# Start-up modulation phase: one joint accumulation for the late shift and scale parts, column sums moved on the tensor engine, and a shorter log-series recurrence

A Trainium2 kernel in raw Bass, reviewed for correctness before it was run.

## The reference

~~~python
import jax, jax.numpy as jnp
from jax import lax
import numpy as np
D_MODEL = 1024
BATCH = 1
SEQ = 1024
DEPTH = 1
CHUNK = 64
RNN_WIDTH = 1024
RNN_HEADS = 8
RNN_HEAD_DIM = RNN_WIDTH // RNN_HEADS
CONV_WIDTH = 4
LRU_C = 8.0
SGU_WIDTH = 1024
SGU_GROUPS = 8
SGU_GROUP_DIM = SGU_WIDTH // SGU_GROUPS
SGU_BLOCK = 2 * CHUNK
D_FF = 3 * D_MODEL
FFN_CONV_WIDTH = 3
N_BRANCHES = 2
N_MOD = 6
EPS = 1e-6
IN_COLS = 2 * RNN_WIDTH + 2 * SGU_WIDTH + N_BRANCHES * D_MODEL
kernel_name = "hybrid_rglru_sgu_convffn_block"
def _rmsnorm(x, g):
    x32 = x.astype(jnp.float32)
    y = x32 * lax.rsqrt(jnp.mean(x32 * x32, axis=-1, keepdims=True) + EPS)
    return (y * g.astype(jnp.float32)).astype(x.dtype)
def _layernorm(x, g, b):
    x32 = x.astype(jnp.float32)
    mu = jnp.mean(x32, axis=-1, keepdims=True)
    var = jnp.mean(jnp.square(x32 - mu), axis=-1, keepdims=True)
    y = (x32 - mu) * lax.rsqrt(var + EPS)
    return (y * g.astype(jnp.float32) + b.astype(jnp.float32)).astype(x.dtype)
def _modulated_norm(x, g, shift, scale):
    return _rmsnorm(x, g) * (1.0 + scale[:, None, :]) + shift[:, None, :]
def _causal_dwconv(x, w, b):
    k_width = w.shape[0]
    seq = x.shape[1]
    xp = jnp.pad(x, ((0, 0), (k_width - 1, 0), (0, 0)))
    y = b + xp[:, 0:seq, :] * w[0]
    for k in range(1, k_width):
        y = y + xp[:, k:k + seq, :] * w[k]
    return y
def _block_diag(x, w, b):
    bsz, seq, _ = x.shape
    xh = x.reshape(bsz, seq, RNN_HEADS, RNN_HEAD_DIM)
    y = jnp.einsum("bshi,hij->bshj", xh, w)
    return y.reshape(bsz, seq, RNN_WIDTH) + b
def _lin_combine(left, right):
    a_l, u_l = left
    a_r, u_r = right
    return a_l * a_r, a_r * u_l + u_r
def _rg_lru(x, w_a, b_a, w_x, b_x, lam):
    r = jax.nn.sigmoid(_block_diag(x, w_a, b_a).astype(jnp.float32))
    i = jax.nn.sigmoid(_block_diag(x, w_x, b_x).astype(jnp.float32))
    log_a = LRU_C * r * jax.nn.log_sigmoid(lam.astype(jnp.float32))
    a = jnp.exp(log_a)
    mult = jnp.sqrt(-jnp.expm1(2.0 * log_a))
    u = mult * (i * x.astype(jnp.float32))
    _, h = lax.associative_scan(_lin_combine, (a, u), axis=1)
    return h.astype(x.dtype)
def _spatial_gating(u, v, ln_g, ln_b, w_s, b_s):
    bsz, seq, _ = v.shape
    n_blk = seq // SGU_BLOCK
    v = _layernorm(v, ln_g, ln_b)
    vb = v.reshape(bsz, n_blk, SGU_BLOCK, SGU_GROUPS, SGU_GROUP_DIM)
    mask = jnp.tril(jnp.ones((SGU_BLOCK, SGU_BLOCK), dtype=w_s.dtype))
    mixed = jnp.einsum("gts,bnsgd->bntgd", w_s * mask, vb)
    mixed = mixed + jnp.transpose(b_s)[None, None, :, :, None]
    return u * mixed.reshape(bsz, seq, SGU_WIDTH)
def setup_inputs(seed: int = 0) -> dict:
    key = jax.random.key(seed)
    ks = jax.random.split(key, 26)
    def nrm(k, shape, scale):
        return jax.random.normal(k, shape, jnp.float32) * scale
    a_c = jax.random.uniform(ks[12], (DEPTH, RNN_WIDTH), jnp.float32, 0.9, 0.999)
    s = a_c ** (1.0 / LRU_C)
    lru_lambda = jnp.log(s) - jnp.log1p(-s)
    return {
        "x": nrm(ks[0], (BATCH, SEQ, D_MODEL), 1.0),
        "c": nrm(ks[1], (BATCH, D_MODEL), 1.0),
        "w_ada": nrm(ks[2], (DEPTH, D_MODEL, N_MOD * D_MODEL), D_MODEL ** -0.5),
        "b_ada": nrm(ks[3], (DEPTH, N_MOD * D_MODEL), 0.02),
        "norm_mix_g": 1.0 + nrm(ks[4], (DEPTH, D_MODEL), 0.05),
        "w_in": nrm(ks[5], (DEPTH, D_MODEL, IN_COLS), D_MODEL ** -0.5),
        "rnn_conv_w": nrm(ks[6], (DEPTH, CONV_WIDTH, RNN_WIDTH), CONV_WIDTH ** -0.5),
        "rnn_conv_b": nrm(ks[7], (DEPTH, RNN_WIDTH), 0.02),
        "lru_w_a": nrm(ks[8], (DEPTH, RNN_HEADS, RNN_HEAD_DIM, RNN_HEAD_DIM), RNN_HEAD_DIM ** -0.5),
        "lru_b_a": nrm(ks[9], (DEPTH, RNN_WIDTH), 0.02),
        "lru_w_x": nrm(ks[10], (DEPTH, RNN_HEADS, RNN_HEAD_DIM, RNN_HEAD_DIM), RNN_HEAD_DIM ** -0.5),
        "lru_b_x": nrm(ks[11], (DEPTH, RNN_WIDTH), 0.02),
        "lru_lambda": lru_lambda,
        "sgu_ln_g": 1.0 + nrm(ks[13], (DEPTH, SGU_WIDTH), 0.05),
        "sgu_ln_b": nrm(ks[14], (DEPTH, SGU_WIDTH), 0.02),
        "sgu_w_s": nrm(ks[15], (DEPTH, SGU_GROUPS, SGU_BLOCK, SGU_BLOCK), SGU_BLOCK ** -0.5),
        "sgu_b_s": 1.0 + nrm(ks[16], (DEPTH, SGU_GROUPS, SGU_BLOCK), 0.1),
        "w_branch_a": nrm(ks[17], (DEPTH, RNN_WIDTH, D_MODEL), RNN_WIDTH ** -0.5),
        "w_branch_b": nrm(ks[18], (DEPTH, SGU_WIDTH, D_MODEL), SGU_WIDTH ** -0.5),
        "w_out": nrm(ks[19], (DEPTH, D_MODEL, D_MODEL), D_MODEL ** -0.5),
        "norm_ffn_g": 1.0 + nrm(ks[20], (DEPTH, D_MODEL), 0.05),
        "w_up": nrm(ks[21], (DEPTH, D_MODEL, 2 * D_FF), D_MODEL ** -0.5),
        "ffn_conv_w": nrm(ks[22], (DEPTH, FFN_CONV_WIDTH, 2 * D_FF), FFN_CONV_WIDTH ** -0.5),
        "ffn_conv_b": nrm(ks[23], (DEPTH, 2 * D_FF), 0.02),
        "w_down": nrm(ks[24], (DEPTH, D_FF, D_MODEL), D_FF ** -0.5),
        "norm_final_g": 1.0 + nrm(ks[25], (D_MODEL,), 0.05),
    }
def reference(x, c, w_ada, b_ada, norm_mix_g, w_in, rnn_conv_w, rnn_conv_b,
              lru_w_a, lru_b_a, lru_w_x, lru_b_x, lru_lambda,
              sgu_ln_g, sgu_ln_b, sgu_w_s, sgu_b_s,
              w_branch_a, w_branch_b, w_out,
              norm_ffn_g, w_up, ffn_conv_w, ffn_conv_b, w_down, norm_final_g):
    split_idx = [RNN_WIDTH, 2 * RNN_WIDTH, 2 * RNN_WIDTH + SGU_WIDTH,
                 2 * RNN_WIDTH + 2 * SGU_WIDTH, 2 * RNN_WIDTH + 2 * SGU_WIDTH + D_MODEL]
    c_act = jax.nn.silu(c)
    for l in range(DEPTH):
        mod = c_act @ w_ada[l] + b_ada[l]
        shift1, scale1, gate1, shift2, scale2, gate2 = jnp.split(mod, N_MOD, axis=-1)
        h = _modulated_norm(x, norm_mix_g[l], shift1, scale1)
        z = h @ w_in[l]
        xr, gr, zu, zv, ga, gb = jnp.split(z, split_idx, axis=-1)
        xr = _causal_dwconv(xr, rnn_conv_w[l], rnn_conv_b[l])
        y_a = _rg_lru(xr, lru_w_a[l], lru_b_a[l], lru_w_x[l], lru_b_x[l], lru_lambda[l])
        y_a = (y_a * jax.nn.gelu(gr)) @ w_branch_a[l]
        y_b = _spatial_gating(jax.nn.gelu(zu), jax.nn.gelu(zv), sgu_ln_g[l], sgu_ln_b[l],
                              sgu_w_s[l], sgu_b_s[l])
        y_b = y_b @ w_branch_b[l]
        merged = jax.nn.sigmoid(ga) * y_a + jax.nn.sigmoid(gb) * y_b
        x = x + gate1[:, None, :] * (merged @ w_out[l])
        h = _modulated_norm(x, norm_ffn_g[l], shift2, scale2)
        hid = _causal_dwconv(h @ w_up[l], ffn_conv_w[l], ffn_conv_b[l])
        act, val = jnp.split(hid, 2, axis=-1)
        x = x + gate2[:, None, :] * ((jax.nn.gelu(act) * val) @ w_down[l])
    return _rmsnorm(x, norm_final_g)
_drawn_inputs = setup_inputs
def setup_inputs(seed=0):
    import zlib
    import numpy as np
    out = dict(_drawn_inputs(seed))
    spreads = {}
    factors = {'lru_b_a': 38.301,
     'lru_b_x': 8.0,
     'sgu_ln_g': 6.996,
     'sgu_ln_b': 28.588,
     'ffn_conv_b': 6.072,
     'rnn_conv_b': 3.577,
     'sgu_b_s': 3.564,
     'norm_ffn_g': 2.725}
    for name, (base, spread) in spreads.items():
        noise = np.random.default_rng([zlib.crc32(name.encode()), seed]).standard_normal(out[name].shape)
        drawn = base * np.exp(spread * noise) if base else spread * noise
        out[name] = __import__('jax').numpy.asarray(drawn.astype(out[name].dtype))
    for name, factor in factors.items():
        out[name] = (out[name] * factor).astype(out[name].dtype)
    return out
~~~

## The kernel before

This version passed the check below.

Parts that the change does not touch are left out, as marked.

~~~python
from contextlib import ExitStack
import concourse.bass as bass
from concourse import mybir
F32 = mybir.dt.float32
F32R = mybir.dt.float32r
ALU = mybir.AluOpType
ACT = mybir.ActivationFunctionType
AX = mybir.AxisListType.X
P = 128
HALF = 512
EPS = 1e-6
LRU_C = 8.0
def build(nc, a, out):
    _, S, D = a["x"].shape
    KT = D // P
    NB = S // P
    G = a["sgu_w_s"].shape[1]
    FT = a["w_down"].shape[1] // P
    NG = FT // KT
    assert S == 2 * HALF and KT == 8 and G == KT and FT % KT == 0 and a["lru_w_a"].shape[2] == P
    CW = a["rnn_conv_w"].shape[1]
    FW = a["ffn_conv_w"].shape[1]
    ROWS = [
# ... lines 24 to 54 left out
    with ExitStack() as ctx:
        def sem(name):
            return ctx.enter_context(nc.semaphore(name))
        BASE = (nc.sbuf_base + 511) // 512 * 512
        KB = 1024
        TILE = 4 * S
        OFF = {}
# ... lines 62 to 71 left out
        QUAD = 8 * HALF * 4
        KH = KT // 2
        HALF_OP = KH * P * 4
# ... lines 75 to 77 left out
        b11, b21, b22, b12 = (yq[:, i, :, :, :] for i in range(4))
        t1q, t2q, t3q = (quad(n, "H", i * QUAD) for i, n in enumerate(("t1q", "t2q", "t3q")))
        t4q = quad("t4q", "Y", 3 * QUAD)
        t1w, t2w = (place(n, [KH, HALF], F32, "H", i * QUAD + QUAD // 2) for i, n in enumerate(("t1w", "t2w")))
        hq = place("hq", [4, 2, KH, HALF], F32R, "MY")
        h11, h21, h22, h12 = (hq[:, i, :, :, :] for i in range(4))
        v1q, v2q, v3q = (quad(n, "MH", i * QUAD) for i, n in enumerate(("v1q", "v2q", "v3q")))
        v4q = quad("v4q", "MY", 3 * QUAD)
        v1w, v2w, v3w = (place(n, [KH, HALF], F32, "MH", i * QUAD + QUAD // 2) for i, n in enumerate(("v1w", "v2w", "v3w")))
        raw = [place(f"raw{i}", [KH, P], F32, r, o) for i, (r, o) in enumerate(
            [("WRAW", i * HALF_OP) for i in range(4)] + [("T", 0), ("T", HALF_OP)])]
        wop = [place(f"wop{i}", [2, KH, P], F32R, "WSP", 2 * i * HALF_OP) for i in range(4)]
        snap_p1 = place("snap_p1", [HALF], F32, "T", 3 * TILE)
        snap_p5 = place("snap_p5", [HALF], F32, "T", 3 * TILE + 4 * HALF)
        snap_u2 = place("snap_u2", [HALF], F32, "BD")
        snap_u2r = place("snap_u2r", [HALF], F32, "T", 2 * TILE)
        xtok = place("xtok", [NB, D], F32, "Y")
        ada_w = [place(f"ada_w{i}", [KT, HALF], F32, r, o * QUAD) for i, (r, o) in enumerate(
            [("H", 0), ("Y", 3), ("H", 1), ("Y", 2)])]
        x0T = place("x0T", [KT, S], F32, "H", 2 * QUAD)
        tn = place("tn", [KT, S], F32, "X")
        sq0 = place("sq0", [S], F32, "T", 1 * TILE)
        prow = place("prow", [4, P], F32, "T", 2 * TILE)
        diag0 = place("diag0", [NB, P], F32, "T", 3 * TILE)
        mod_row = place("mod_row", [HALF], F32, "T", 2 * TILE + 4 * HALF)
        rbc0 = place("rbc0", [S], F32, "T", 1 * TILE)
        part_acc = [place(f"part_acc{i}", [HALF], F32, r, o + i % 2 * 4 * HALF) for i, (r, o) in enumerate(
            [("WSP", 3 * TILE), ("WSP", 3 * TILE), ("T", 3 * TILE), ("T", 3 * TILE)])]
        xc_split = place("xc_split", [2, S], F32R, "X")
        xc = [place(f"xc{i}", [S], F32, "X", (3 - i) * TILE) for i in range(2)]
        gg = [place(f"gg{i}", [S], F32, "X", (4 + i) * TILE) for i in range(2)]
        th, m2 = (place(n, [S], F32, "X", (6 + i) * TILE) for i, n in enumerate(("th", "m2")))
        la_a = place("la_a", [S], F32, "H", 3 * QUAD)
        ti = [place(f"ti{i}", [S], F32, "H", 3 * QUAD + (1 + i) * TILE) for i in range(2)]
        bd_raw = place("bd_raw", [2, P], F32, "BD")
        bd_split = place("bd_split", [2, 2, P], F32R, "BD", 2 * P * 4)
        vv = place("vv", [KT, S], F32, "X")
        tg = [place(f"tg{i}", [S], F32, "T", (1 + i) * TILE) for i in range(2)]
        ws_raw = place("ws_raw", [G, P], F32, "T", 1 * TILE)
        sbias = place("sbias", [G, P], F32, "H", 3 * QUAD + TILE)
        vhat = place("vhat", [G, P], F32, "H", 3 * QUAD + 2 * TILE)
        wsT = place("wsT", [G, P], F32, "H", 3 * QUAD + 3 * TILE)
        YA_AT = {"b11": ("H", 3), "b22": ("Y", 0), "t1": ("H", 0), "t2": ("H", 1), "t3": ("H", 2), "b21": ("Y", 2), "t4": ("Y", 1)}
        ya_quad = {part: quad(f"ya_{part}", r, o * QUAD) for part, (r, o) in YA_AT.items()}
        ya_raw = {part: place(f"ya_raw_{part}", [KH, HALF], F32, r, o * QUAD + QUAD // 2) for part, (r, o) in YA_AT.items()}
        ya_pair = [place("ya_pair0", [2, S], F32, "T", TILE), place("ya_pair1", [3, S], F32, "H", 3 * QUAD)[:, 0:3:2, :]]
        ma = place("ma", [KH, S], F32, "Y", 3 * QUAD)
        yb_split = [place(f"yb_split{k}", [2, S], F32R, "H", ((3 + k // 2) % 4) * QUAD + k % 2 * 2 * TILE) for k in range(KT)]
        merged_split = place("merged_split", [KT, 2, S], F32R, "MH")
        xT = place("xT", [KT, S], F32, "X")
        mt = place("mt", [S], F32, "T", 3 * TILE)
        to1q, to2q, to3q, to4q = (quad(f"to{i + 1}q", "MY", at * QUAD) for i, at in enumerate((3, 0, 1, 2)))
        to2_last = place("to2_last", [HALF], F32, "T", 3 * TILE)
        snap_o1, snap_o5 = (place(n, [HALF], F32, "T", TILE + i * 4 * HALF) for i, n in enumerate(("snap_o1", "snap_o5")))
        sq_o = place("sq_o", [S], F32, "T", 2 * TILE)
        ada_ring = [place(f"ada_ring{i}", [D], F32, "Y", QUAD + at * TILE) for i, at in enumerate((0, 1, 3))]
        ada_acc = place("ada_acc", [D], F32, "Y", QUAD + 2 * TILE)
        QC = 2 * P
        quarter_ring = [place(f"quarter_ring{i}", [QC], F32, "H", 3 * QUAD + i * 4 * QC) for i in range(4)]
        quarter_acc = place("quarter_acc", [QC], F32, "BD", 2 * KB)
        n22, n12 = (place(n, [KH, HALF], F32, "MH", (i + 1) * QUAD) for i, n in enumerate(("n22", "n12")))
        HID_AT = [("MH", 3 * QUAD), ("MH", 3 * QUAD + QUAD // 2), ("T", TILE), ("MH", 0)]
        hid = [place(f"hid{i}", [2, S], F32R, r, o) for i, (r, o) in enumerate(HID_AT)]
# ... lines 141 to 145 left out
        DK = 2
        D_SIZE = 2 * DK * HALF * 4
        D_AT = [("MY", 0), ("MY", 1), ("MH", 1), ("MH", 2), ("MH", 3), ("MY", 4), ("MY", 5),
                ("MH", 4), ("MH", 5), ("MY", 2), ("MY", 3), ("MY", 6), ("MY", 7), ("MH", 6)]
        D_FREED = (1, 1, 2, 3, 3, 4, 4, 5, 5, 6, 6, 7, 7)
        dq = [place(f"dq{i}", [2, DK, HALF], F32, r, o * D_SIZE) for i, (r, o) in enumerate(D_AT)]
        q = place("q", [S], F32, "T", 3 * TILE)
        sq = place("sq", [S], F32, "MY", 3 * QUAD)
        diag = place("diag", [NB, P], F32, "MY", 3 * QUAD + TILE)
        n11_rows, n21 = place("n11_rows", [KH, S], F32, "MH", 3 * QUAD), place("n21", [KH, HALF], F32, "T", TILE)
        n11 = n11_rows[:, :, 0:HALF]
        qf = place("qf", [S], F32, "MH", QUAD)
        sqf = [place(f"sqf{i}", [HALF], F32, "MH", QUAD + TILE + i * 4 * HALF) for i in range(4)]
        fin = place("fin", [KT, S], F32, "MY")
        otok = place("otok", [NB, D], F32, "MY", 8 * TILE)
# ... lines 161 to 174 left out
        g1h = const("g1h", [KT])
        cact = const("cact", [KT])
        hba = const("hba", [KT])
        hbx = const("hbx", [KT])
        la4 = const("la4", [KT])
        la4n = const("la4n", [KT])
        lt = const("lt", [6, KT])
        rs = const("rs", [KT])
        stats = const("stats", [2, 6])
# ... lines 184 to 194 left out
        XSLOT = (1, 2, 3)
        SCALE_PARTS = (0, 2)
        PE_ROWS = ((0, 1, 2, 4), (3, 4, 5), (), ())
        COPIER = (1, 1, 0, 1, 1, 1, 1, 1)
        ps = [ctx.enter_context(nc.psum_tensor(f"ps{i}", [P, 2, HALF], F32)) for i in range(4)]
# ... lines 200 to 205 left out
        rows_landed = [sem(f"rows_landed{i}") for i in range(2)]
        ada_landed = [[sem(f"ada_landed{p}_{i}") for i in range(2)] for p in range(4)]
        xT_psum, xT_copied = sem("xT_psum"), [sem("xT_copied_act"), sem("xT_copied_dve")]
        x_squared, x_root, x_diag, x_rbc = sem("x_squared"), sem("x_root"), sem("x_diag"), sem("x_rbc")
        vch, silu_t, cact_ready, lam_e, lru_consts = (sem(x) for x in ("vector_step", "silu_t", "cact_ready", "lam_e", "lru_consts"))
        rbc_kept, acc_ready, row_sum, row_ready, cols_ready, s1_ready, shift_ready = (
            sem(x) for x in ("rbc_kept", "acc_ready", "row_sum", "row_ready", "cols_ready", "s1_ready", "shift_ready"))
        tn_ready, norm_hi, norm_lo, spilled = sem("tn_ready"), sem("norm_hi"), sem("norm_lo"), sem("spilled")
        u_made, sum_hi, sum_lo = sem("u_made"), sem("sum_hi"), sem("sum_lo")
# ... lines 215 to 248 left out
        H = [slice(h * HALF, (h + 1) * HALF) for h in range(2)]
        HB = NB // 2
        SEQ = [("G", 0), ("G", 1)] + [("R", m) for m in range(KT)] + [("ZV", i) for i in range(4)]
        SEQ += [("G", g) for g in range(2, KT)] + [(kind, i) for kind in ("ZU", "A", "B", "O") for i in range(4)]
        NF = len(SEQ)
        IN_HI, IN_LO = 2 + 2 * KH, 4
        YA_SUMS = 4 * KH
        O_SUMS, O_PARTS = 2 * YA_SUMS, 8
        O_ORDER = ("t1", "t2", "t1_last", "t2_last", "t3", "t3_last", "t4", "t4_last")
        O_HIGH = ("t1", "t2", "t1_last", "t3", "t2_last", "t3_last", "t4", "t4_last")
        SEQ += [("U", u) for u in range(FT)]
        NP = FT // 2 - 2
        CHUNKS = [(c, c + DK) for c in range(0, NP, DK)]
        SEQ += [("M", 0)] + [("D", (KT // 2) * c + i) for c in range(len(CHUNKS)) for i in range(KT // 2)] + [("L", 0)]
        ENDS = [slice(0, HALF), slice(HALF, HALF + 2 * P), slice(HALF + 2 * P, S)]
        NE = len(ENDS) * KT
        PLAIN = 2
        LATE = (PLAIN + 1, PLAIN + 3)
        ND = KT + KT * len(CHUNKS)
        assert CHUNKS[-1][1] == NP
        AT = {item: pos for pos, item in enumerate(SEQ)}
        BANKS = [(ps[2], ps[1]), (ps[0], ps[3])]
        V_BLOCK = {AT["G", 2 + b] if b < 6 else AT["ZU", b - 6]: b for b in range(NB)}
        ADA_AT = {AT["B", 0]: 2, AT["B", 1]: 3}
        SUMS_AT = {AT["B", 1]: 2, AT["B", 3]: 3}
        QUARTER_AT = {pos: V_BLOCK[pos] for pos in V_BLOCK}
        QUARTERS = 2 * D // QC
        EARLY = KT * QUARTERS
# ... lines 277 to 324 left out
        NU = first_op["U", 0]
        def hid_slot(u):
            return 3 if u == FT - 1 else u % 3
        HI_ORDER = ("b11", "t1", "t2", "t3", "b21", "t4", "b22")
        LO_ORDER = ("b11", "t1", "t3", "b21", "t2", "t4", "b22")
        BLOCK_ORDER = ("b11", "t1", "t2", "b22", "t3", "b21", "t4")
        YA_MADE = tuple(YA_AT)
        PLACE_OF = {"b11": (0, 1), "t1": (0, 2), "b21": (0, 3), "t4": (0, 4), "t2": (1, 1), "b22": (1, 2), "t3": (2, 1)}
        PER_PAIR = (4, 2, 1)
# ... lines 334 to 371 left out
        x_keep = nc.dram_tensor("x_keep", (P, KT, S), F32, kind="Internal").ap()
        ya_keep = nc.dram_tensor("ya_keep", (P, KT, S), F32, kind="Internal").ap()
        yt_keep = nc.dram_tensor("yt_keep", (P, KH, 2, S), F32, kind="Internal").ap()
        hid_keep = nc.dram_tensor("hid_keep", (P, 7, 2, FT // 2, HALF), F32, kind="Internal").ap()
        gate_keep = nc.dram_tensor("gate_keep", (P, 2 * KT, S), F32, kind="Internal").ap()
        block = ctx.enter_context(nc.Block())
        @block.sync
        def _(sp):
# ... lines 380 to 387 left out
            def load_modulation(p):
                c0 = (D if p in SCALE_PARTS else 0) + p // 2 * HALF
                for i, k in enumerate((slice(0, KH), slice(KH, KT))):
                    sp.dma_start(ada_w[p][:, k, :], w_ada[:, k, c0:c0 + HALF]).then_inc(ada_landed[p][i], 16)
            def weights(pos, start=0, stop=4):
                kind, u = item = SEQ[pos]
# ... lines 394 to 667 left out
        def _(pe):
            PRODUCTS = ((0, 0), (0, 1), (1, 0))
# ... lines 670 to 709 left out
            ROW_IN = (ps[3], ps[2])
            COLS = ps[3][:, 1, :]
            def keep_busy(out, tile):
                nc.tensor.matmul(out, ident[:, :], tile, start=True, stop=True)
            def modulation_rows(p, rows):
                for k in rows:
                    pe.wait_ge(ada_landed[p][k // KH], 16)
                    nc.tensor.matmul(ROW_IN[p][0:1, 0, :], cact[:, k:k + 1], ada_w[p][:, k, :],
                                     start=(k == PE_ROWS[p][0]), stop=False)
            def add_row(p):
                pe.wait_ge(acc_ready, p + 1)
                nc.tensor.matmul(ROW_IN[p][0:1, 0, :], ones[:, 0:1], part_acc[p][:, :], start=False, stop=True).then_inc(row_sum, 1)
            def row_to_columns(p):
# ... lines 723 to 726 left out
                last.then_inc(cols_ready, 1)
            def part_columns(p):
                pe.wait_ge(acc_ready, p + 1)
                column_sums(part_acc[p], KH, COLS[:, KH * p:KH * p + KH]).then_inc(cols_ready, 1)
            pe.wait_ge(xT_copied[1], COPIER[:6].count(1))
# ... lines 732 to 750 left out
            keep_busy(ps[1][:, 0, 0:HALF // 2], ada_w[0][:, 0, 0:HALF // 2])
            pe.wait_ge(shift_ready, 1)
            def set_free(pos, tile):
                if pos < 2:
# ... lines 755 to 781 left out
            NORM_BLOCKS = (b11, t1q, t2q, b22, t3q, b21, t4q)
            YA_BLOCKS = tuple(ya_quad[part][:, :, :, :] for part in BLOCK_ORDER)
            UP_BLOCKS = (h11, v1q, v2q, h22, v3q, h21, v4q)
# ... lines 785 to 846 left out
            BLOCKS = ((b11, b12), (b21, b22))
            def normed(k, x, h):
                return BLOCKS[k // KH][h][:, x, k % KH, :]
            FIRST = BANKS[0] + BANKS[1]
            def first_gates():
                def gate_tile(s, ks, halves=(0, 1)):
                    for k in ks:
                        pe.wait_ge(norm_lo, k + 1)
# ... lines 855 to 863 left out
                        for h in range(2):
                            nc.tensor.matmul(FIRST[s][:, h, :], wop[s][:, w, 0, :], normed(0, x, h),
                                             start=(w == 0 and x == 0), stop=False)
                pe.wait_ge(norm_hi, 1)
                for s in range(2):
                    ready(s)
                    first_parts(s, ((0, 0), (1, 0)))
                pe.wait_ge(norm_lo, 1)
                for s in range(2):
                    first_parts(s, ((0, 1),))
                gate_tile(2, (0,))
                for s in range(3):
                    gate_tile(s, (1,))
                for s in range(3):
                    gate_tile(s, (2, 3)).then_inc(used, 1)
                    if s == 1:
                        part_columns(2)
                gate_tile(3, range(KH), (0,))
                pe.wait_ge(s1_ready, 2)
                part_columns(3)
                pe.wait_ge(shift_ready, 2)
                gate_tile(3, range(KH), (1,)).then_inc(used, 1)
                for k in range(KH, KT - 2):
                    for s in range(4):
                        gate_tile(s, (k,))
                for s in range(4):
                    gate_tile(s, (KT - 2, KT - 1)).then_inc(used, 1)
            def block_diag(m, banks):
                pe.wait_ge(xc_lo, m + 1)
                pe.wait_ge(bd_lo, m + 1)
                pe.wait_ge(gelu_done, m + 1)
                for j in range(2):
                    for w, x in PRODUCTS:
                        for h in range(2):
                            last = nc.tensor.matmul(banks[j][:, h, :], bd_split[:, w, j, :], xc_split[:, x, H[h]],
# ... lines 899 to 1043 left out
            UPPER = ((h11, h12), (h21, h22))
# ... lines 1045 to 1075 left out
            LB, OB = BANKS[(len(SEQ) - 1) % 2], BANKS[len(SEQ) % 2]
            OUT_BANK = (OB[0], OB[1], OB[0], OB[1], OB[0], OB[1], LB[1], OB[0])
# ... lines 1078 to 1125 left out
            FIRST_OF = [cols.start // P for cols in ENDS]
# ... lines 1127 to 1171 left out
        def _(act):
# ... lines 1173 to 1197 left out
            for c in range(4):
# ... lines 1199 to 1209 left out
                if c == 1:
                    act.wait_ge(param_T, 1)
                    param_copy(0)
                    act.wait_ge(param_col, 1)
                    nc.scalar.activation(cact[:, :], C("c", 0, KT), ACT.Tanh, scale=0.5).then_inc(silu_t, 1)
                    act.wait_ge(lam_e, 1)
                    nc.scalar.activation(lt[:, 1, :], lt[:, 0, :], ACT.Exp, scale=-1.0).then_inc(lam_e, 1)
                    act.wait_ge(eps_made, 1)
                    nc.scalar.activation(sd[:, :], epsc, ACT.Sqrt)
# ... lines 1219 to 1253 left out
            hi(1)
            act.wait_ge(shift_ready, 1)
            norm_high(0)
            hi(2)
            for k in range(1, KH):
                norm_high(k)
            for n in range(3, 7):
                hi(n)
            act.wait_ge(shift_ready, 2)
            norm_high(KH)
            hi(7)
# ... lines 1265 to 1375 left out
            OUT = {"G": gate_tanh, "ZV": v_gelu, "ZU": u_gelu}
# ... lines 1377 to 1567 left out
            def part_high(j, part):
# ... lines 1569 to 1582 left out
                elif part == "b21":
                    act.wait_ge(*part_landed(j, "t1"))
                    dst, src = part_b[a], gb[:, H[0]]
                elif part == "t4":
                    act.wait_ge(*raw_made(j, "t4"))
                    act.wait_ge(*part_landed(j, "b21"))
# ... lines 1589 to 1616 left out
            for pos in range(NF + PLAIN, len(SEQ) - 1):
# ... lines 1618 to 1628 left out
                for w in range(7):
                    if w in (1, 2, 3) and not (w > 1 and (kind, u) == ("U", PLAIN)):
                        snap(pos, w - 1)
                    if kind == "U":
# ... lines 1633 to 1639 left out
                        if u >= 2 * NP + 1:
                            if w == 5:
                                hid_high(u - 1)
                            if u == 2 * NP + 1 and w in (0, 3, 6):
                                part_high(j, {0: "b21", 3: "t4", 6: "b22"}[w])
                        elif u == PLAIN:
                            if w == 2:
                                snap(pos, 2)
                                part_high(j, "t1")
                        elif u % 2:
                            if u == PLAIN + 1 and w == 1:
                                part_high(j, "t3")
# ... lines 1652 to 1659 left out
                            if w == 6:
                                part_high(j + 1, "b11")
                        elif w in (2, 5, 6):
                            part_high(j, {2: "t1", 5: "t2", 6: "t3"}[w])
                    if n0 + w + 3 < n_ops:
# ... lines 1665 to 1670 left out
            LB, OB = BANKS[(len(SEQ) - 1) % 2], BANKS[len(SEQ) % 2]
            OUT_BANK = (OB[0], OB[1], OB[0], OB[1], OB[0], OB[1], LB[1], OB[0])
# ... lines 1673 to 1714 left out
        def _(dve):
            V = nc.vector
            steps = [0]
            def step_number(ins):
                steps[0] += 1
                ins.then_inc(vch, 1)
                return steps[0]
            def step(ins):
                dve.wait_ge(vch, step_number(ins))
            def lo(n):
# ... lines 1725 to 1744 left out
            TERMS = 9
            V.memset(eps_t[:, :], EPS).then_inc(eps_made, 1)
            for i in range(NB):
                if COPIER[i] == 1:
                    dve.wait_ge(xT_psum, i + 1)
                    V.tensor_copy(x0T[:, :, i * P:(i + 1) * P], blocks(ps[XSLOT[i % 3]])).then_inc(xT_copied[1], 1)
                if i == 3:
                    dve.wait_ge(silu_t, 1)
                    step(V.tensor_scalar(cact[:, :], cact[:, :], 1.0, 0.5, ALU.add, ALU.mult))
                    V.tensor_tensor(cact[:, :], cact[:, :], C("c", 0, KT), ALU.mult).then_inc(cact_ready, 1)
                    step(V.tensor_scalar(lt[:, 2, :], lam, -1.0, None, ALU.mult))
                    V.tensor_tensor(lt[:, 0, :], lt[:, 2, :], lam, ALU.max).then_inc(lam_e, 1)
            def log_start():
                dve.wait_ge(lam_e, 2)
                step(V.tensor_scalar(lt[:, 2, :], lt[:, 1, :], 2.0, None, ALU.add))
                step(V.reciprocal(lt[:, 2, :], lt[:, 2, :]))
                step(V.tensor_tensor(lt[:, 1, :], lt[:, 1, :], lt[:, 2, :], ALU.mult))
                step(V.tensor_tensor(lt[:, 2, :], lt[:, 1, :], lt[:, 1, :], ALU.mult))
                step(V.tensor_scalar(lt[:, 3, :], lt[:, 2, :], 1.0 / (2 * TERMS + 1), 1.0 / (2 * TERMS - 1), ALU.mult, ALU.add))
            def log_terms(*terms):
                for j in terms:
                    step(V.tensor_tensor(lt[:, 3, :], lt[:, 3, :], lt[:, 2, :], ALU.mult))
                    step(V.tensor_scalar(lt[:, 3, :], lt[:, 3, :], 1.0 / (2 * j + 1), None, ALU.add))
            def log_end():
                step(V.tensor_tensor(lt[:, 3, :], lt[:, 3, :], lt[:, 1, :], ALU.mult))
                step(V.tensor_scalar(lt[:, 4, :], lam, 0.0, None, ALU.min))
                step(V.scalar_tensor_tensor(lt[:, 4, :], lt[:, 3, :], -2.0, lt[:, 4, :], ALU.mult, ALU.add))
                V.tensor_scalar(la4[:, :], lt[:, 4, :], LRU_C / 2, None, ALU.mult).then_inc(lru_consts, 1)
                V.tensor_scalar(la4n[:, :], lt[:, 4, :], -LRU_C / 2, None, ALU.mult).then_inc(lru_consts, 1)
                V.tensor_scalar(hba[:, :], C("lru_b_a", 0, KT), 0.5, None, ALU.mult).then_inc(lru_consts, 1)
                V.tensor_scalar(hbx[:, :], C("lru_b_x", 0, KT), 0.5, None, ALU.mult).then_inc(lru_consts, 1)
            def mod_pieces(p, ks):
                acc, mine = part_acc[p], [k for k in range(KT) if k not in PE_ROWS[p]]
                for k in ks:
                    dve.wait_ge(ada_landed[p][k // KH], 16)
                    if k == mine[0]:
                        ins = V.tensor_scalar(acc[:, :], ada_w[p][:, k, :], cact[:, k:k + 1], None, ALU.mult)
                    else:
                        ins = V.scalar_tensor_tensor(acc[:, :], ada_w[p][:, k, :], cact[:, k:k + 1], acc[:, :], ALU.mult, ALU.add)
                    if k == mine[-1]:
                        ins.then_inc(acc_ready, 1)
                    else:
                        step(ins)
            def mod_columns(p):
                dve.wait_ge(cols_ready, p + 1)
                c0 = (KT if p in SCALE_PARTS else 0) + p // 2 * KH
                return V.tensor_tensor(mod[:, c0:c0 + KH], ps[3][:, 1, KH * p:KH * p + KH], C("b_ada", c0, KH), ALU.add)
            def scale_columns(p):
                step(mod_columns(p))
                ins = modulation(s1, 1, "norm_mix_g", p // 2 * KH, p // 2 * KH + KH)
                ins.then_inc(s1_ready, 1)
                dve.wait_ge(s1_ready, p // 2 + 1)
            dve.wait_ge(cact_ready, 1)
            log_start()
            dve.wait_ge(x_root, 1)
            step(V.reciprocal(rs[:, :], rs[:, :]))
            V.tensor_tensor(diag0[:, :, :], ident[:, :].unsqueeze(1).to_broadcast([P, NB, P]),
                            rs[:, :].unsqueeze(2).to_broadcast([P, NB, P]), ALU.mult).then_inc(x_diag, 1)
            mod_pieces(0, (3, 5, 6, 7))
            def normed(k):
                if k == 0:
                    dve.wait_ge(rbc_kept, 1)
                    for e in range(2):
                        dve.wait_ge(xT_copied[e], COPIER.count(e))
                V.scalar_tensor_tensor(tn[:, k, :], x0T[:, k, :], s1[:, k:k + 1], rbc0[:, :], ALU.mult, ALU.mult).then_inc(tn_ready, 1)
            def norm_low(k):
                dve.wait_ge(norm_hi, k + 1)
                low = yq[:, 0:4:3, :, k, :] if k < KH else yq[:, 1:3, :, k - KH, :]
                V.scalar_tensor_tensor(low[:, :, 1, :], tn[:, k, :].rearrange("p (h t) -> p h t", t=HALF), mod[:, k:k + 1],
                                       low[:, :, 0, :].bitcast(F32), ALU.add, ALU.subtract).then_inc(norm_lo, 1)
# ... lines 1815 to 1817 left out
            def u_low(i):
                dst, src = u_of[i]
                if i in (0, 3):
                    dve.wait_ge(sum_hi, 1 if i == 0 else 2 + KH)
                if i < 2:
                    dve.wait_ge(u_made, 2 + i)
                if i in (0, 3):
                    V.tensor_tensor(dst[:, 1, :, :], src, dst[:, 0, :, :].bitcast(F32), ALU.subtract).then_inc(sum_lo, 1)
                else:
                    for k in range(KH):
                        bias = mod[:, KH + k:KH + k + 1] if i == 1 else dsh1[:, k:k + 1]
                        dve.wait_ge(sum_hi, (KH + 1) * (i - 1) + k + 2)
                        last = V.scalar_tensor_tensor(dst[:, 1, k, :], src[:, k, :], bias, dst[:, 0, k, :].bitcast(F32),
                                                      ALU.add, ALU.subtract)
                    last.then_inc(sum_lo, 1)
            mod_pieces(1, (0, 1, 2))
            log_terms(7, 6)
            scale_columns(0)
            mod_pieces(1, (6, 7))
            normed(0)
            lo(0)
            normed(1)
            mod_columns(1).then_inc(shift_ready, 1)
            lo(1)
            normed(2)
            norm_low(0)
            lo(2)
            norm_low(1)
            normed(3)
            norm_low(2)
            norm_low(3)
            lo(3)
            mod_pieces(2, range(KT))
            mod_pieces(3, range(2))
            lo(4)
            scale_columns(2)
            mod_pieces(3, range(2, KT))
            normed(4)
            mod_columns(3).then_inc(shift_ready, 1)
            lo(5)
            dve.wait_ge(shift_ready, 2)
            V.tensor_tensor(dsh1[:, :], mod[:, KH:KT], mod[:, 0:KH], ALU.subtract).then_inc(dsh_ready, 1)
            lo(6)
            norm_low(4)
            normed(5)
            lo(7)
            log_terms(5)
            norm_low(5)
            normed(6)
            normed(7)
            norm_low(6)
            norm_low(7)
            u_sum(t1w[:, :, :], tn[:, 0:KH, H[1]], tn[:, 0:KH, H[0]])
            dve.wait_ge(u_made, 1)
            u_sum(t2w[:, :, :], tn[:, KH:KT, H[1]], t1w[:, :, :])
            u_low(0)
            dve.wait_ge(u_made, 2)
            dve.wait_ge(norm_lo, KT)
            u_sum(tn[:, KH:KT, H[0]], tn[:, KH:KT, H[0]], t2w[:, :, :])
            log_terms(4)
            lo(8)
            lo(9)
            u_low(1)
            lo(10)
            u_sum(tn[:, 0:KH, H[1]], tn[:, KH:KT, H[1]], tn[:, 0:KH, H[1]])
            def conv(m, banks, weights, n):
                x, src = xc[m % 2], flat(banks[0])
                dve.wait_ge(tap0, m + 1)
                for d in range(1, CW):
                    if d == CW - 1:
                        weights(n)
                        dve.wait_ge(vch, middle)
                    tap = V.scalar_tensor_tensor(x[:, d:S], src[:, 0:S - d], C("rnn_conv_w", (CW - 1 - d) * KT + m), x[:, d:S],
                                                 ALU.mult, ALU.add)
                    if d < CW - 2:
                        step(tap)
                    elif d == CW - 2:
                        middle = step_number(tap)
                tap.then_inc(conv_done, 1)
# ... lines 1897 to 1918 left out
            FIRST_OPS = ((), (0, 1), (), (2,), (3,), (4, 5), (6, 7))
            QUARTER_OPS = ((0,), (1, 2), (), (3,), (4,), (5,), (6, 7))
            def quarter_piece(j, k):
# ... lines 1922 to 1924 left out
                if k == 0:
                    V.tensor_scalar(w[:, :], w[:, :], cact[:, 0:1], None, ALU.mult).then_inc(ring_used, 1)
                else:
                    dve.wait_ge(*quarter_used(j, k - 1))
                    if k == KT - 1 and j:
                        dve.wait_ge(ada_psum, j)
                    dst = quarter_acc if k == KT - 1 else w
                    V.scalar_tensor_tensor(dst[:, :], w[:, :], cact[:, k:k + 1], before[:, :], ALU.mult, ALU.add)\
                     .then_inc(ring_used, 1)
            def quarter_columns(j, bank):
                n, c0 = QC // P, 2 * KT + QC // P * j
                dve.wait_ge(ada_psum, j + 1)
                step(V.tensor_reduce(mod[:, c0:c0 + n], blocks(bank)[:, 0:n, :], axis=AX, op=ALU.add))
                V.tensor_tensor(mod[:, c0:c0 + n], mod[:, c0:c0 + n], C("b_ada", c0, n), ALU.add).then_inc(mod_ready, 1)
            def v_stats(b, bank):
                dve.wait_ge(v_psum, b + 1)
                V.bn_stats(stats[:, 0, :], bank[:, 0, :])
                step(V.bn_stats(stats[:, 1, :], bank[:, 1, :]))
                V.bn_aggr(mv[:, :], stats[:, :, :].rearrange("p a b -> p (a b)")).then_inc(var_ready, 1)
            def v_norm(b, bank):
                dve.wait_ge(sd_ready, b + 1)
                step(V.reciprocal(rsd[:, :], sd[:, :]))
                V.tensor_scalar(vhat[:, :, :], blocks(bank), mv[:, 0:1], rsd[:, 0:1], ALU.subtract, ALU.mult)\
                 .then_inc(vhat_ready, 1)
            def mix_out(b, bank):
                dve.wait_ge(mix_psum, b + 1)
                step(V.tensor_tensor(blocks(bank), blocks(bank),
                                     pc[:, col["sgu_ln_g"]:col["sgu_ln_g"] + G].unsqueeze(2).to_broadcast([P, G, P]), ALU.mult))
                V.tensor_tensor(vv[:, :, b * P:(b + 1) * P], blocks(bank), sbias[:, :, :], ALU.add).then_inc(mixed_ready, 1)
# ... lines 1954 to 2003 left out
            for pos in range(2, AT["B", 0]):
# ... lines 2005 to 2009 left out
                for w in range(7):
# ... lines 2011 to 2062 left out
                    if item == ("A", 1) and w in (1, 2, 6) or item == ("A", 2) and w == 0:
                        gate_a({1: 0, 2: 1, 6: 2, 0: 3}[w])
                    if item == ("A", 3):
                        for k in ((), (), (0, 1), (2, 3), (), (4, 5), (6,))[w]:
                            yb_low(k)
                        if w == 3:
                            gate_a(4)
                        if w == 6:
                            gate_a(5)
                            yb_low(7)
                    if item == ("A", 0) and w == 5:
                        lo(n0 + 7)
                    if (w or m is None) and not (item == ("A", 0) and w == 4):
                        lo(n0 + w + 3)
                    if pos == 2 and w == 6:
                        log_terms(3, 2, 1, 0)
                        log_end()
                    if b is not None and b + 1 < NB and w == 4:
                        v_stats(b + 1, past[0])
                    if pos in QUARTER_AT:
                        for k in (QUARTER_OPS if QUARTER_AT[pos] else FIRST_OPS)[w]:
                            quarter_piece(QUARTER_AT[pos], k)
            def ada_piece(e, k):
                slot, landed = ring_place(e, k)
                acc, w, used_before = ada_acc, ada_ring[slot], EARLY + KT * (e - 2) + k
                dve.wait_ge(ring_landed[slot], landed)
                if k == 0:
                    if e > 2:
                        dve.wait_ge(ada_psum, QUARTERS + e - 2)
                    V.tensor_scalar(acc[:, :], w[:, :], cact[:, 0:1], None, ALU.mult).then_inc(ring_used, 1)
                else:
                    dve.wait_ge(ring_used, used_before)
                    V.scalar_tensor_tensor(acc[:, :], w[:, :], cact[:, k:k + 1], acc[:, :], ALU.mult, ALU.add)\
                     .then_inc(ring_used, 1)
                if k == KT - 1:
                    dve.wait_ge(ring_used, used_before + 1)
                    dve.sem_inc(ada_sum, 1)
            def mod_part(e, bank):
                dve.wait_ge(ada_psum, QUARTERS + e - 1)
                part, sums = mod[:, (e + 2) * KT:(e + 3) * KT], bank[:, 0, 0:KT]
                if e == 2:
                    sums = part
                    step(V.tensor_reduce(part, blocks(bank), axis=AX, op=ALU.add))
                V.tensor_tensor(part, sums, C("b_ada", (e + 2) * KT, KT), ALU.add).then_inc(mod_ready, 1)
            def gate_b(t):
# ... lines 2108 to 2110 left out
                if t:
                    dve.wait_ge(mb_done, t)
                step(V.scalar_tensor_tensor(mt[:, :], tg[t % 2][:, :], 1.0, flat(BANKS[AT["B", t // 2] % 2][t % 2]),
                                            ALU.add, ALU.mult))
                dve.wait_ge(ma_done, t + 1)
# ... lines 2116 to 2155 left out
            def block_sums(item, part):
# ... lines 2157 to 2159 left out
                if part == 0:
# ... lines 2161 to 2166 left out
                    V.tensor_tensor(a21, a11, a21, ALU.subtract).then_inc(s_made, 1)
                elif part == 1:
                    dve.wait_ge(f_lo, n0 + 1)
                    dve.wait_ge(s_made, made + 2)
# ... lines 2171 to 2206 left out
            dve.wait_ge(vch, gated)
            step(V.tensor_tensor(xT[:, KT - 1, H[1]], xT[:, KT - 1, H[1]], mt[:, H[1]], ALU.add))
            dve.wait_ge(t_made, O_SUMS - 3)
            difference(to2_last[:, :], xT[:, KT - 1, H[1]], xT[:, KH - 1, H[0]])
# ... lines 2211 to 2220 left out
            def rms_diag(h):
                dve.wait_ge(ss_root, 1 + h)
                step(inverse_root(h))
                V.tensor_tensor(diag[:, HB * h:HB * h + HB, :], ident[:, :].unsqueeze(1).to_broadcast([P, HB, P]),
                                rs[:, HB * h:HB * h + HB].unsqueeze(2).to_broadcast([P, HB, P]), ALU.mult)\
# ... lines 2226 to 2564 left out
            LB, OB = BANKS[(len(SEQ) - 1) % 2], BANKS[len(SEQ) % 2]
            OUT_BANK = (OB[0], OB[1], OB[0], OB[1], OB[0], OB[1], LB[1], OB[0])
# ... lines 2567 to 2606 left out
def kernel(**inputs):
# ... lines 2608 to 2612 left out
    for name, value in inputs.items():
        value = np.ascontiguousarray(value)
        arrays[f"in_{name}"] = value
        aps[name] = nc.dram_tensor(f"in_{name}", value.shape, mybir.dt.from_np(value.dtype), kind="ExternalInput").ap()
    out = nc.dram_tensor("out_x", inputs["x"].shape, F32, kind="ExternalOutput").ap()
# ... lines 2618 to 2621 left out
~~~

## The change

The change shortens the Vector engine's start-up work. Modulation parts 2 and 3 are accumulated together through a strided view `ada_late` into one two-row accumulator `late_acc`, with eight instructions instead of sixteen. The tensor engine forms both sets of column sums back to back inside the fourth gate tile. The log series is rewritten as `(acc + 1/(2j+1)) * z^2`, so that each term costs one fused instruction, and the weight splits and log terms are reordered to fill waits.

~~~diff
--- before.py
+++ after.py
@@ -93,8 +93,10 @@
         snap_u2r = place("snap_u2r", [HALF], F32, "T", 2 * TILE)
         xtok = place("xtok", [NB, D], F32, "Y")
         ada_w = [place(f"ada_w{i}", [KT, HALF], F32, r, o * QUAD) for i, (r, o) in enumerate(
             [("H", 0), ("Y", 3), ("H", 1), ("Y", 2)])]
+        ada_late = place("ada_late", [6, KT, HALF], F32, "H", QUAD)
+        late_acc = place("late_acc", [2, HALF], F32, "T", 3 * TILE)
         x0T = place("x0T", [KT, S], F32, "H", 2 * QUAD)
         tn = place("tn", [KT, S], F32, "X")
         sq0 = place("sq0", [S], F32, "T", 1 * TILE)
         prow = place("prow", [4, P], F32, "T", 2 * TILE)
@@ -875,13 +877,13 @@
                 for s in range(3):
                     gate_tile(s, (1,))
                 for s in range(3):
                     gate_tile(s, (2, 3)).then_inc(used, 1)
-                    if s == 1:
-                        part_columns(2)
-                gate_tile(3, range(KH), (0,))
+                gate_tile(3, (0, 1), (0,))
+                part_columns(2)
+                part_columns(3)
+                gate_tile(3, (2, 3), (0,))
                 pe.wait_ge(s1_ready, 2)
-                part_columns(3)
                 pe.wait_ge(shift_ready, 2)
                 gate_tile(3, range(KH), (1,)).then_inc(used, 1)
                 for k in range(KH, KT - 2):
                     for s in range(4):
@@ -1759,15 +1761,14 @@
                 step(V.tensor_scalar(lt[:, 2, :], lt[:, 1, :], 2.0, None, ALU.add))
                 step(V.reciprocal(lt[:, 2, :], lt[:, 2, :]))
                 step(V.tensor_tensor(lt[:, 1, :], lt[:, 1, :], lt[:, 2, :], ALU.mult))
                 step(V.tensor_tensor(lt[:, 2, :], lt[:, 1, :], lt[:, 1, :], ALU.mult))
-                step(V.tensor_scalar(lt[:, 3, :], lt[:, 2, :], 1.0 / (2 * TERMS + 1), 1.0 / (2 * TERMS - 1), ALU.mult, ALU.add))
+                step(V.tensor_scalar(lt[:, 3, :], lt[:, 2, :], 1.0 / (2 * TERMS + 1), None, ALU.mult))
             def log_terms(*terms):
                 for j in terms:
-                    step(V.tensor_tensor(lt[:, 3, :], lt[:, 3, :], lt[:, 2, :], ALU.mult))
-                    step(V.tensor_scalar(lt[:, 3, :], lt[:, 3, :], 1.0 / (2 * j + 1), None, ALU.add))
+                    step(V.scalar_tensor_tensor(lt[:, 3, :], lt[:, 3, :], 1.0 / (2 * j + 1), lt[:, 2, :], ALU.add, ALU.mult))
             def log_end():
-                step(V.tensor_tensor(lt[:, 3, :], lt[:, 3, :], lt[:, 1, :], ALU.mult))
+                step(V.scalar_tensor_tensor(lt[:, 3, :], lt[:, 3, :], 1.0, lt[:, 1, :], ALU.add, ALU.mult))
                 step(V.tensor_scalar(lt[:, 4, :], lam, 0.0, None, ALU.min))
                 step(V.scalar_tensor_tensor(lt[:, 4, :], lt[:, 3, :], -2.0, lt[:, 4, :], ALU.mult, ALU.add))
                 V.tensor_scalar(la4[:, :], lt[:, 4, :], LRU_C / 2, None, ALU.mult).then_inc(lru_consts, 1)
                 V.tensor_scalar(la4n[:, :], lt[:, 4, :], -LRU_C / 2, None, ALU.mult).then_inc(lru_consts, 1)
@@ -1795,8 +1796,9 @@
                 ins.then_inc(s1_ready, 1)
                 dve.wait_ge(s1_ready, p // 2 + 1)
             dve.wait_ge(cact_ready, 1)
             log_start()
+            log_terms(8, 7)
             dve.wait_ge(x_root, 1)
             step(V.reciprocal(rs[:, :], rs[:, :]))
             V.tensor_tensor(diag0[:, :, :], ident[:, :].unsqueeze(1).to_broadcast([P, NB, P]),
                             rs[:, :].unsqueeze(2).to_broadcast([P, NB, P]), ALU.mult).then_inc(x_diag, 1)
@@ -1829,12 +1831,10 @@
                         dve.wait_ge(sum_hi, (KH + 1) * (i - 1) + k + 2)
                         last = V.scalar_tensor_tensor(dst[:, 1, k, :], src[:, k, :], bias, dst[:, 0, k, :].bitcast(F32),
                                                       ALU.add, ALU.subtract)
                     last.then_inc(sum_lo, 1)
-            mod_pieces(1, (0, 1, 2))
-            log_terms(7, 6)
+            mod_pieces(1, (0, 1, 2, 6, 7))
             scale_columns(0)
-            mod_pieces(1, (6, 7))
             normed(0)
             lo(0)
             normed(1)
             mod_columns(1).then_inc(shift_ready, 1)
@@ -1846,23 +1846,31 @@
             normed(3)
             norm_low(2)
             norm_low(3)
             lo(3)
-            mod_pieces(2, range(KT))
-            mod_pieces(3, range(2))
+            for k in range(KT):
+                for p in (2, 3):
+                    dve.wait_ge(ada_landed[p][k // KH], 16)
+                piece = ada_late[:, 0:6:5, k, :]
+                if k == 0:
+                    step(V.tensor_scalar(late_acc[:, :, :], piece, cact[:, 0:1], None, ALU.mult))
+                elif k < KT - 1:
+                    step(V.scalar_tensor_tensor(late_acc[:, :, :], piece, cact[:, k:k + 1], late_acc[:, :, :], ALU.mult, ALU.add))
+                else:
+                    V.scalar_tensor_tensor(late_acc[:, :, :], piece, cact[:, k:k + 1], late_acc[:, :, :], ALU.mult, ALU.add)\
+                     .then_inc(acc_ready, 2)
             lo(4)
+            lo(5)
             scale_columns(2)
-            mod_pieces(3, range(2, KT))
+            mod_columns(3).then_inc(shift_ready, 1)
             normed(4)
-            mod_columns(3).then_inc(shift_ready, 1)
-            lo(5)
             dve.wait_ge(shift_ready, 2)
             V.tensor_tensor(dsh1[:, :], mod[:, KH:KT], mod[:, 0:KH], ALU.subtract).then_inc(dsh_ready, 1)
             lo(6)
             norm_low(4)
             normed(5)
             lo(7)
-            log_terms(5)
+            log_terms(6)
             norm_low(5)
             normed(6)
             normed(7)
             norm_low(6)
@@ -1873,9 +1881,9 @@
             u_low(0)
             dve.wait_ge(u_made, 2)
             dve.wait_ge(norm_lo, KT)
             u_sum(tn[:, KH:KT, H[0]], tn[:, KH:KT, H[0]], t2w[:, :, :])
-            log_terms(4)
+            log_terms(5)
             lo(8)
             lo(9)
             u_low(1)
             lo(10)
@@ -2074,9 +2082,9 @@
                         lo(n0 + 7)
                     if (w or m is None) and not (item == ("A", 0) and w == 4):
                         lo(n0 + w + 3)
                     if pos == 2 and w == 6:
-                        log_terms(3, 2, 1, 0)
+                        log_terms(4, 3, 2, 1)
                         log_end()
                     if b is not None and b + 1 < NB and w == 4:
                         v_stats(b + 1, past[0])
                     if pos in QUARTER_AT:
~~~

## The check

The check is the build for the chip, then a run in the instruction-level simulator with its race detector on. The run must end, and the outputs must be finite and agree with the reference within bounds. The ways it can end:

A. it passes
B. a data race: two accesses to the same memory (SBUF, PSUM or DRAM) that nothing orders, a PSUM bank conflict among them
C. a semaphore race: a wait that different increments can meet, or an increment or clear that is not ordered with a wait and can change what the wait sees
D. deadlock or hang: instructions wait on each other for ever, whether the build finds the cycle, the simulator stops, or the run times out
E. NaN or inf turns up in an output or on the way
F. wrong values: finite, but they differ from the reference by more than the check allows
G. a read of memory that was never written or still holds another tile's data, or an access out of bounds
H. the build refuses the kernel: no space, an operand or instruction that the hardware rules do not allow, or a check of the builder such as low-precision accumulation
I. the chip stops the program with an error

## The review, before the run

**Aliased views.** `ada_late` starts at H + QUAD, and each of its six rows is KT·HALF·4 = 16384 bytes, which is one QUAD. Row 0 is therefore `ada_w[2]` at ("H", 1). Row 5 is H + 6·QUAD, which is `ada_w[3]` at ("Y", 2) if Y follows H's four QUADs. The region table is hidden, but the sizes fit that layout. The step is 5·4096 = 20480 elements, below the 16-bit limit. `late_acc` rows fall at T + 3·TILE and 2048 bytes later, exactly `part_acc[2]` and `part_acc[3]`. The earlier tenant `diag0` has been consumed, because `normed(0)` waited on `rbc_kept`.

**Loads.** Each k waits `ada_landed[p][k // KH]` at 16 for both parts. The two halves of a part are issued consecutively by `load_modulation`, so waiting for the second half before `lo(4)` creates no cycle.

**Counts.** `acc_ready` goes 1, 2, then 4 through `.then_inc(acc_ready, 2)`. The waits for 3 and 4 are both met. An increment of 2 on a compute instruction is unusual but probably legal.

**Progress.** `lo(5)` now precedes `scale_columns(2)`. It needs `hi(5)`, which ACT issues before its `shift_ready` 2 wait. If that slot needs `used` at 2, it comes from `gate_tile(1, (2, 3))`, which PE reaches before `part_columns(2)`. `norm_high(KH)` still follows both `shift_ready` 2 and `normed(4)`. No deadlock found.

**Log series.** The start is z²/19. Terms 8,7 then 6, 5 and 4,3,2,1 add 1/17 down to 1/3, and `log_end` applies `(acc + 1)·z`. This is the same polynomial, and every link is a `step`.

**Gate tile 3.** Splitting half 0 into (0,1) and (2,3) keeps the k order. Half 1 still waits for `shift_ready` 2, so it cannot overwrite unread columns.

**Least trusted: the bank `COLS = ps[3][:, 1, :]`.** Part 2's sums go to columns 8:12 and part 3's to 12:16. One half of `ps[3]` is 512 fp32, so both lie in one 2 KiB bank on all 128 partitions.

Before the change, PE ran `part_columns(2)`, later `pe.wait_ge(s1_ready, 2)`, then `part_columns(3)`. That wait put DVE's read in `scale_columns(2)` before PE's next write to the bank. PE uses `s1` for nothing else visible, so guarding the bank appears to be the wait's purpose.

Now `part_columns(2)` and `part_columns(3)` are adjacent, and `s1_ready` is awaited only afterwards. The `acc_ready` 4 wait inside the second call gives no separation, because one instruction raised the count from 2 to 4. DVE still does `dve.wait_ge(cols_ready, p + 1)`, which is 3 for p = 2. It may read columns 8:12 as soon as the first group completes, while PE writes 12:16. No semaphore orders that read against that write in either direction.

The bytes are disjoint but the bank is shared. The Trainium skill's PSUM page says a TensorE write and a VectorE read of one bank and quadrant collide even at disjoint columns. Overlap in time is also plausible: DVE has only `lo(4)` and `lo(5)` between its sums and the read, and PE may reach the sums late. Waiting for `cols_ready` 4 before the first read, or restoring the `s1_ready` wait, would close it.

**A second, similar place.** `mod_pieces(1, (0, 1, 2, 6, 7))` now raises `acc_ready` to 2 before `scale_columns(0)` reads columns 0:4. Formerly that increment came after the read and so ordered `row_to_columns(1)` behind it. Whether hidden PE lines wait for `s1_ready` 1 cannot be seen.

The main doubt is whether the detector works by bank or only by bytes.

A 23%, B 63%, C 2%, D 3%, E 1%, F 2%, G 1%, H 4%, I 1%.

Forecast: B

## The result

The version read memory that it had not written, or went out of bounds.

~~~text
RuntimeError: Attempt to read data for sbuf tensor ada_late_83 (id: 40) accessed memory that's potentially conflicting with
  - ada_w2_81 (line 71, 
~~~

## The repair

A later version passed the same check. Against the failing version:

~~~diff
--- before.py
+++ after.py
@@ -87,30 +87,32 @@
         raw = [place(f"raw{i}", [KH, P], F32, r, o) for i, (r, o) in enumerate(
             [("WRAW", i * HALF_OP) for i in range(4)] + [("T", 0), ("T", HALF_OP)])]
         wop = [place(f"wop{i}", [2, KH, P], F32R, "WSP", 2 * i * HALF_OP) for i in range(4)]
         snap_p1 = place("snap_p1", [HALF], F32, "T", 3 * TILE)
         snap_p5 = place("snap_p5", [HALF], F32, "T", 3 * TILE + 4 * HALF)
         snap_u2 = place("snap_u2", [HALF], F32, "BD")
         snap_u2r = place("snap_u2r", [HALF], F32, "T", 2 * TILE)
         xtok = place("xtok", [NB, D], F32, "Y")
         ada_w = [place(f"ada_w{i}", [KT, HALF], F32, r, o * QUAD) for i, (r, o) in enumerate(
-            [("H", 0), ("Y", 3), ("H", 1), ("Y", 2)])]
+            [("H", 0), ("Y", 3)])]
         ada_late = place("ada_late", [6, KT, HALF], F32, "H", QUAD)
-        late_acc = place("late_acc", [2, HALF], F32, "T", 3 * TILE)
+        ada_w += [ada_late[:, i, :, :] for i in (0, 5)]
         x0T = place("x0T", [KT, S], F32, "H", 2 * QUAD)
         tn = place("tn", [KT, S], F32, "X")
         sq0 = place("sq0", [S], F32, "T", 1 * TILE)
         prow = place("prow", [4, P], F32, "T", 2 * TILE)
         diag0 = place("diag0", [NB, P], F32, "T", 3 * TILE)
         mod_row = place("mod_row", [HALF], F32, "T", 2 * TILE + 4 * HALF)
         rbc0 = place("rbc0", [S], F32, "T", 1 * TILE)
         part_acc = [place(f"part_acc{i}", [HALF], F32, r, o + i % 2 * 4 * HALF) for i, (r, o) in enumerate(
-            [("WSP", 3 * TILE), ("WSP", 3 * TILE), ("T", 3 * TILE), ("T", 3 * TILE)])]
+            [("WSP", 3 * TILE), ("WSP", 3 * TILE)])]
+        late_acc = place("late_acc", [2, HALF], F32, "T", 3 * TILE)
+        part_acc += [late_acc[:, i, :] for i in range(2)]
         xc_split = place("xc_split", [2, S], F32R, "X")
         xc = [place(f"xc{i}", [S], F32, "X", (3 - i) * TILE) for i in range(2)]
         gg = [place(f"gg{i}", [S], F32, "X", (4 + i) * TILE) for i in range(2)]
         th, m2 = (place(n, [S], F32, "X", (6 + i) * TILE) for i, n in enumerate(("th", "m2")))
         la_a = place("la_a", [S], F32, "H", 3 * QUAD)
         ti = [place(f"ti{i}", [S], F32, "H", 3 * QUAD + (1 + i) * TILE) for i in range(2)]
         bd_raw = place("bd_raw", [2, P], F32, "BD")
         bd_split = place("bd_split", [2, 2, P], F32R, "BD", 2 * P * 4)
         vv = place("vv", [KT, S], F32, "X")
@@ -1854,18 +1856,19 @@
                 if k == 0:
                     step(V.tensor_scalar(late_acc[:, :, :], piece, cact[:, 0:1], None, ALU.mult))
                 elif k < KT - 1:
                     step(V.scalar_tensor_tensor(late_acc[:, :, :], piece, cact[:, k:k + 1], late_acc[:, :, :], ALU.mult, ALU.add))
                 else:
                     V.scalar_tensor_tensor(late_acc[:, :, :], piece, cact[:, k:k + 1], late_acc[:, :, :], ALU.mult, ALU.add)\
                      .then_inc(acc_ready, 2)
             lo(4)
             lo(5)
+            dve.wait_ge(cols_ready, 4)
             scale_columns(2)
             mod_columns(3).then_inc(shift_ready, 1)
             normed(4)
             dve.wait_ge(shift_ready, 2)
             V.tensor_tensor(dsh1[:, :], mod[:, KH:KT], mod[:, 0:KH], ALU.subtract).then_inc(dsh_ready, 1)
             lo(6)
             norm_low(4)
             normed(5)
             lo(7)
~~~

## Which parts matter

Each of these was run through the same check:

- only the part of the repair at lines 107 to 107 (from `[("WSP", 3 * TILE), ("WSP", 3 * TILE), ("T", 3 * TILE), ("T", 3 * TILE`) of the failing version: read memory that it had not written, or went out of bounds, as before
- only the part of the repair at lines 1863 to 1863 (from `scale_columns(2)`) of the failing version: read memory that it had not written, or went out of bounds, as before
- the repair without its part at lines 96 to 98 (from `[("H", 0), ("Y", 3), ("H", 1), ("Y", 2)])]`) of the failing version: read memory that it had not written, or went out of bounds, as before
- the repair without its part at lines 1863 to 1863 (from `scale_columns(2)`) of the failing version: failed with a data race ("PsumBankConflict: PSUM bank conflict (core 0): DVE READ(ps3) and the earlier PE WRITE(ps3) both use PSUM bank 7, partitions 0-31, and nothing orders them: the earlier instruction is PE instruction #177 and engine DVE is only synchronized with PE instructions through #173. Two engines may not access one 2048-byte PSUM bank within the same 32-partition quadrant at the same time, reads included and whether or not their bytes overlap (here partitions 0-127 on PE and 0-127 on DVE): the bank is one single-ported RAM per partition and the hardware does not arbi")

## Why

The failing lines are the new placements, not the arithmetic on them.

`ada_late = place("ada_late", [6, KT, HALF], F32, "H", QUAD)` makes a second, separate tensor over bytes that already belong to `ada_w[2]`, placed at ("H", 1). QUAD is 8·512·4 = 16384 bytes, and one row of `ada_late` is KT·HALF·4 = 16384 bytes. Row 0 is therefore exactly `ada_w[2]`. Row 5 starts at H + 6·QUAD, which is `ada_w[3]` at ("Y", 2) if Y begins four QUADs after H.

The loads write through the old names: `sp.dma_start(ada_w[p][:, k, :], ...)`. The Vector engine then waits for `ada_landed` and reads `piece = ada_late[:, 0:6:5, k, :]`. No visible line writes `ada_late` under its own name. The simulator tracks which tensor the bytes belong to, and here the last writer was `ada_w2`. It refuses the read: "Attempt to read data for sbuf tensor ada_late_83 (id: 40) accessed memory that's potentially conflicting with - ada_w2_81". The data had landed; it had landed under another tensor's name.

This comes before the other fault. `part_columns(2)` waits for `acc_ready` 3, which only the last of the eight `ada_late` reads raises, so the first of those reads stops the run.

The lines that remove this refusal are the ones at 96 to 98 of the failing version. Of the four `ada_w` tensors they place only `ada_w0` and `ada_w1`; they drop the early `late_acc` line and add `ada_w += [ada_late[:, i, :, :] for i in (0, 5)]`. The load and the read now use one tensor. The repair without this part fails as before, and the other two parts tried alone also fail as before. Plain overlap is not what is refused: after the repair, rows 1 and 2 of `ada_late` still overlie `x0T` at H + 2·QUAD, and the version passes. For this fault the repair changes ownership only; if Y begins four QUADs after H, addresses stay the same, and the instructions do too.

`late_acc` over `part_acc[2]` and `part_acc[3]` is the same pattern: Vector writes `late_acc` and the tensor engine reads `part_acc[p]`. The repair makes those two entries slices of `late_acc`. No run leaves out that part alone, so its necessity follows from the same rule but is not run.

`dve.wait_ge(cols_ready, 4)` before `scale_columns(2)` has nothing to do with the refused read. It cures a second, real fault. Without it the repaired version fails with "PsumBankConflict: PSUM bank conflict (core 0): DVE READ(ps3) and the earlier PE WRITE(ps3) both use PSUM bank 7". The change put `part_columns(2)` and `part_columns(3)` side by side and moved `pe.wait_ge(s1_ready, 2)` behind both. Inside `scale_columns(2)` the Vector engine waits for `cols_ready` 3, not 4, before it reads, so its read of part 2's columns was unordered against the writes of part 3's columns. Waiting for 4 puts the read after both groups.

The reordered weight splits and the shortened log series stand unchanged in the version that passes, so they are not at fault. The message is cut off after `ada_w2`, so it does not show whether `ada_w3` was also listed.

## On a chip

The refused read would do no harm on a chip as far as the code shows: the load and the read name the same addresses (for `ada_w[3]`, if Y begins four QUADs after H), and `ada_landed` orders them, so the objection is the checker's. The second fault behind it could do harm whenever the two accesses overlap in time: by the Trainium skill's page "PSUM — Partial Sum Buffer", a TensorE write and a VectorE read of one bank and quadrant at the same time raise an error, and the read mostly returns wrong data, even on disjoint columns.

## The review in hindsight

The review missed the first failure in its "Aliased views" paragraph. It worked out "Row 0 is therefore `ada_w[2]` at ("H", 1)" and that `late_acc` falls on "exactly `part_acc[2]` and `part_acc[3]`", and took matching addresses as enough. It assumed, unchecked, that bytes written under one placed tensor may be read under another, and gave G 1%. Here the simulator refused the read, because the bytes were last written under another tensor's name, `ada_w2`.

The code pointed that way. To give data a second name, visible lines such as these slice one placed tensor: `b11, b21, b22, b12 = (yq[:, i, :, :, :] ...`, and `n11 = n11_rows[:, :, 0:HALF]`. The new lines called `place` again, and the writer `load_modulation` still used `ada_w[p]`.

The forecast of B described a real fault that comes second. The step about adjacent `part_columns` calls and the lost `s1_ready` wait is confirmed by the run without the `cols_ready` wait, and "Waiting for `cols_ready` 4 before the first read" is the repair's line. Its "second, similar place" at part 1 is unchanged in the version that passes, so the check finds no fault there.

## What to carry to other kernels

When a change adds a second placed tensor over live bytes, check under which name the bytes were last written and under which they are read. Matching addresses and a semaphore do not satisfy a checker that tracks ownership; derive both names as slices of one tensor. When a wait is moved past an instruction, ask which memory it was guarding: a PSUM bank shared by disjoint columns still needs the read ordered against every write that another engine makes to the same quadrants of that bank. One fault found does not show which comes first, so follow the instructions in time order through to the earliest objection.
